# A change to a kernel

A Trainium2 kernel in raw Bass. Each change is traced through the code before it is run; then its result is given, and at the end why.

## The inputs

From the reference program:

~~~python
D_MODEL = 1024
BATCH = 1
SEQ = 256
DEPTH = 1
DEC_BATCH = 8
DEC_SEQ = 8
PAST_LEN = 1024
PAGE_SIZE = 128
HEAD_DIM = 64
N_FOX_HEADS = 8
N_MOBA_HEADS = 8
FOX_WIDTH = N_FOX_HEADS * HEAD_DIM
MOBA_WIDTH = N_MOBA_HEADS * HEAD_DIM
IN_WIDTH = 3 * FOX_WIDTH + N_FOX_HEADS + 3 * MOBA_WIDTH
FOX_QBLOCK = 128
MOBA_BLOCK = 256
MOBA_TOPK = 3
MOBA_QCHUNK = 16
T5_BUCKETS = 32
T5_MAX_DIST = 128
N_GROUPS = 4
EXPERTS_PER_GROUP = 8
N_EXPERTS = N_GROUPS * EXPERTS_PER_GROUP
TOPK_IN_GROUP = 2
D_EXPERT = D_MODEL // 4
MOE_ROW_BLOCK = 128
RMS_EPS = 1e-6
kernel_name = 'hymba_fox_moba_hmoe_decode_step'
~~~

The reference program's inputs, by name, type and shape:

~~~text
x_prompt: float32 [1, 256, 1024]
x_sample: float32 [8, 8, 1024]
cache_fox_k: float32 [1, 80, 128, 8, 64]
cache_fox_v: float32 [1, 80, 128, 8, 64]
cache_fox_logf: float32 [1, 80, 128, 8]
cache_moba_k: float32 [1, 80, 128, 8, 64]
cache_moba_v: float32 [1, 80, 128, 8, 64]
page_table: int32 [8, 8]
c_prompt: float32 [1, 1024]
c_sample: float32 [8, 1024]
w_ada: float32 [1, 1024, 6144]
b_ada: float32 [1, 6144]
g_attn: float32 [1, 1024]
w_in: float32 [1, 1024, 3080]
b_forget: float32 [1, 8]
g_out_fox: float32 [1, 512]
g_out_moba: float32 [1, 512]
t5_bias: float32 [32, 8]
w_out: float32 [1, 1024, 1024]
g_ffn: float32 [1, 1024]
w_router_group: float32 [1, 1024, 4]
b_router_group: float32 [1, 4]
w_router_expert: float32 [1, 1024, 32]
b_router_expert: float32 [1, 32]
w1: float32 [1, 32, 1024, 256]
w3: float32 [1, 32, 1024, 256]
w2: float32 [1, 32, 256, 1024]
g_final: float32 [1024]
~~~

## The kernel

This version passes the check below. Parts that the changes do not touch are left out, as marked.

~~~python
from contextlib import ExitStack
import numpy as np
import concourse.bass as bass
from concourse import mybir
F32 = mybir.dt.float32
I32 = mybir.dt.int32
U32 = mybir.dt.uint32
ALU = mybir.AluOpType
ACT = mybir.ActivationFunctionType
AX = mybir.AxisListType
P = 128
D = 1024
KC = D // P
NP = 256
NB = 8
NQ = 8
NS = NB * NQ
NT = NP + NS
TILES = [(0, P), (P, P), (2 * P, NS)]
# ... lines 20 to 29 left out
NE = NG * EPG
DE = 256
FC = DE // P
BLK = 64
ASSIGN = 2 * NT
SORTED = ASSIGN + BLK
MAXOV = (ASSIGN - 1) // BLK
BUCKETS = 32
# ... lines 38 to 49 left out
NLATE = P
# ... lines 51 to 54 left out
def make_constants():
    c = np.zeros((P, NCONST + NEARLY + NLATE), np.float32)
    k, m = np.arange(P)[:, None], np.arange(P)[None, :]
    def put(name, v):
        a, b = CONST[name]
        c[:, a:b] = v
    put("ident", k == m)
    put("ones", 1.0)
    put("suf_lo", (k // 32 == m // 32) & (k > m))
    put("suf_page", k // 32 > m // 32)
    head, group, query = 2 * (m // 32) + m // 8 % 2, m // 16 % 2, m % 8
    put("pick", np.where(k < 64, (group == 0) & (k % 8 == head), (group == 1) & (k % 64 == 8 * head + query)))
    put("pick_own", (k < 64) & (k % 8 == query))
    seq = np.arange(NB)[None, :]
    put("of_seq", (k >= 64) | (k // 8 == seq))
    put("of_seq_own", (k < 64) & (k // 8 == seq))
    put("moba_neg", np.where(k // 16 % 2 == 1, NEG, 0.0))
    put("causal", np.where(np.arange(2 * P)[None, :] <= P + k, 0.0, NEG))
    j, q = np.arange(P)[:, None], np.arange(NS)[None, :]
    put("own_mask", np.where((j // NQ == q // NQ) & (q <= j), 0.0, NEG))
    put("neg_prefix", np.where((j // NQ == q // NQ) & (j <= q), -1.0, 0.0))
    put("before", k < m)
    put("block_no", np.array([[1, 2, 3, 4]]))
    put("iota32", np.arange(NE)[None, :])
    put("iota_ov", np.arange(MAXOV)[None, :])
    put("lane", k % 32)
    put("row_no", k % BLK)
# ... lines 82 to 88 stand in the diff
    half = BUCKETS // 2
    large = half + (np.log(np.maximum(dist, 1).astype(np.float32) / half) / np.float32(np.log(P / half))
                    * half).astype(np.int32)
    bucket = np.where(dist < half, dist, np.minimum(large, BUCKETS - 1))
# ... lines 93 to 96 left out
def trunk_kernel(nc, ins, outs):
# ... lines 98 to 105 left out
    scr_h = nc.dram_tensor("scr_h", (NT, D), F32).ap()
    scr_g = nc.dram_tensor("scr_g", (NSEQ, D), F32).ap()
    scr_y = nc.dram_tensor("scr_y", (ASSIGN + MAXOV * BLK, D), F32).ap()
    y_halves = scr_y[0:ASSIGN, :].rearrange("r (h n) -> (r h) n", h=2)
    with ExitStack() as ctx:
# ... lines 111 to 114 left out
        RS = 3
        SLOT = 8 * D
# ... lines 117 to 119 left out
        slot = [ring[:, i * SLOT:(i + 1) * SLOT] for i in range(RS)]
        eplace = [3, 2, 1, 0]
        eslot = [ring[:, i * ESLOT:(i + 1) * ESLOT] for i in eplace]
        work = sb("work", [P, 19456])
# ... lines 124 to 138 left out
        def const(name, rows=P):
            a, b = CONST[name]
            return cst[0:rows, a:b] if a < NCONST else early[0:rows, a - NCONST:b - NCONST]
# ... lines 142 to 157 left out
        def region(a, n):
            return work[:, a:a + n]
# ... lines 160 to 197 left out
        y_st = region(14848, D).rearrange("p (a n) -> p a n", a=2)
# ... lines 199 to 202 left out
        y_a = region(0, 3 * D).rearrange("p (t d) -> p t d", t=3)
        y_b3 = [region(3072, D), region(4096, D), region(17408, D)]
        small = sb("small", [P, 640])
# ... lines 206 to 214 left out
        rt = sb("rt", [P, 254])
# ... lines 216 to 228 left out
        wt = rt[:, 174:180].rearrange("p (a t) -> p a t", a=2)
        ids = rt[:, 180:186].rearrange("p (a t) -> p a t", a=2)
        poss = rt[:, 192:198].rearrange("p (a t) -> p a t", a=2)
        ss_f = rt[:, 198:201]
        ei8 = sb("ei8", [P, 3, 8], U32)
        posu = sb("posu", [P, 6], U32)
        y_row = sb("y_row", [P, NE], U32)
        row_tok = sb("row_tok", [P, ASSIGN // P], U32)
        NJ = ASSIGN // P
# ... lines 238 to 241 left out
        back_no = region(17264, NLATE)
        whole = region(17248, 6)
        frac = region(17254, 6)
        sel_e = small[:, 108:204].rearrange("p (t n) -> p t n", t=3)
        A = region(16064, 192).rearrange("p (a t n) -> p a t n", a=2, t=3)
        Asum = small[:, 204:300].rearrange("p (t n) -> p t n", t=3)
        rank = small[:, 300:396].rearrange("p (t n) -> p t n", t=3)
        tmp6 = region(15872, 192).rearrange("p (i n) -> p i n", i=6)
        tmp3 = small[:, 396:492].rearrange("p (t n) -> p t n", t=3)
        place_m = small[:, 492:588].rearrange("p (t n) -> p t n", t=3)
        cnt = p_half[:, 0:32]
        start = p_half[:, 32:64]
        extra = p_half[:, 64:96]
        ovb = p_half[:, 96:128]
        rowf = p_half[:, 128:160]
        ov_off = p_half[:, 160:192]
# ... lines 258 to 265 stand in the diff
        mr_s = [rstd[:, NP:], region(18176, NS)]
        e_sig = region(17408, DE).rearrange("p (a n) -> p a n", a=2)
# ... lines 268 to 273 stand in the diff
        assert MAXOV == 9
        ps = [ctx.enter_context(nc.psum_tensor(f"ps{i}", [P, 512], F32)) for i in range(8)]
        ring_in = [sem(f"ring_in{i}") for i in range(RS)]
        k_in = [sem(f"k_in{g}") for g in range(2)]
# ... lines 278 to 281 left out
        out_mm = sem("out_mm")
        table_in, cst_in, c_in, par_in, x_in, small_in = [sem(n) for n in (
            "table_in", "cst_in", "c_in", "par_in", "x_in", "small_in")]
        head_in = sem("head_in")
        y_in = [sem(f"y_in{t}") for t in range(3)]
        names = """fin_x fin_scaled v_row pool_set page_in c_exp ada_half ada_row mod_tp head_tp head_ev x_tp
# ... lines 288 to 293 left out
            lg_ready sel_rdy rank_mm tabs slot idx_mm idx h_out htok_tp htok_ev g2_tp g2_ev sort_tp
            sorted_a sorted_v h_mm h_exp hid hid_tp hid_t y_ev_a y_ev_v y_dma0 y_dma1 ov_in ov_hx ov_h ov_exp
            ov_hid zero_dma fin_sq fin_sqrt fin_v fin_out r_a""".split()
        S = {n: sem(n) for n in names}
# ... lines 298 to 302 left out
        FIRST = HELD + 1
# ... lines 304 to 310 left out
        PROJ = ([(True, 2, j * P, j) for j in range(8)]
# ... lines 312 to 314 left out
        def proj_evac(r):
            transposed, _, _, d = PROJ[r]
# ... lines 317 to 339 left out
        OUT_ROUNDS = ([(m, 0, NP) for m in range(4)] + [(m, 0, NT) for m in range(4, KC)]
# ... lines 341 to 344 left out
        def _(sp):
            sp.dma_start(c_row[0:1, :], c_prompt).then_inc(c_in, 16)
            sp.dma_start(c_row[1:NSEQ, :], c_sample).then_inc(c_in, 16)
# ... lines 348 to 399 left out
            sp.wait_ge(S["sort_tp"], 2 * (ASSIGN // P))
# ... lines 401 to 407 left out
            def load_w2_dyn(e, k, inc):
                if W2_PARTS[k] == 1:
                    sp.dma_start(w2_of[k], expert_at(w2, e, "o (k p) n -> p (o k) n")).then_inc(inc, 16)
                else:
                    for f in range(FC):
                        sp.dma_start(w2_rows[k][f], w2[0, bass.ds(e, 1), f * P:(f + 1) * P, :]
# ... lines 414 to 417 left out
            with sp.Fori(0, (NE - HELD - 2) // HELD) as turn:
                for k in range(HELD):
# ... lines 420 to 423 left out
                    sp.wait_ge(out_mm, turn * HELD + k + 1)
                    load_w2_dyn(e - 2, k, w2_in[k])
            for e in (NE - 2, NE - 1):
                sp.wait_ge(out_mm, e - HELD + 1)
                load_w2(e, place(e)[0])
            sp.wait_ge(out_mm, 26 + 1)
            sp.wait_ge(c_in, 48)
            sp.dma_start(g_prompt, scr_g[0:1, :].partition_broadcast(P).rearrange("p o n -> p (o n)")
                         ).then_inc(par_in, 16)
            sp.dma_start(g_sample[0:NS, :], bass.AP(scr_g.tensor, D, [[D, NB], [0, NQ], [1, D]])
# ... lines 434 to 440 stand in the diff
                    e = sp.value_load(ov_i[0:1, bass.ds(i + MAXOV, 1)], min_val=0, max_val=NE - 1)
# ... lines 442 to 447 stand in the diff
        @block.gpsimd
        def _(pool):
            nc.gpsimd.memset(page_no[:], 0).then_inc(S["pool_set"], 1)
            zeros = work[0:BLK, 9216:9216 + D]
            nc.gpsimd.memset(zeros, 0.0).then_inc(S["pool_set"], 1)
# ... lines 453 to 459 left out
            pool.wait_ge(S["pool_set"], 1)
# ... lines 461 to 467 left out
            pool.indirect_dma_start(logf_pages, None, cache_fox_logf[0].rearrange("r t h -> r (t h)"),
                                    bass.IndirectOffsetOnAxis(page_no[:, 0:1], 0)).then_inc(S["logf_in"], 16)
# ... lines 470 to 478 left out
            pool.wait_ge(S["pool_set"], 2)
            pool.dma_start(scr_y[ASSIGN:, :].rearrange("(j p) d -> p j d", p=BLK),
                           zeros.unsqueeze(1).broadcast_to([BLK, MAXOV, D])).then_inc(S["zero_dma"], 16)
# ... lines 482 to 508 left out
            def load_values(p):
# ... lines 510 to 513 left out
                for g in range(2):
                    load_rows(cache_v[g], slot[1 + p % 2][:, 4096 * g:4096 * g + 4096], p, v_in[p % 2])
# ... lines 516 to 526 left out
            pool.dma_start(back_no, consts[:, NCONST + NEARLY:]).then_inc(small_in, 16)
            for t, (t0, n) in enumerate(TILES):
                pool.wait_ge(S["htok_ev"], 6 + 2 * t)
                pool.dma_start(scr_h[t0:t0 + n, :], h_tok[0:n, t, :]).then_inc(S["h_out"], 16)
            pool.wait_ge(S["idx"], 1)
            pool.wait_ge(S["h_out"], 16 * 3)
            for j in range(NJ):
                pool.indirect_dma_start(h_rows[:, j, :], None, scr_h, bass.IndirectOffsetOnAxis(row_tok[:, j:j + 1], 0)
                                        ).then_inc(rows_in[j][0], 16)
            pool.wait_ge(S["sorted_a"], ASSIGN // P)
            pool.wait_ge(S["sorted_v"], ASSIGN // P)
            pool.wait_ge(S["tabs"], 1)
            def block_columns(e, par, first=False):
                r = pool.value_load(start_i[0:1, bass.ds(e, 1)], min_val=0, max_val=ASSIGN)
                if not first:
                    pool.wait_ge(S["h_mm"], e - 1)
                nc.gpsimd.tensor_copy(h_cur[:, par], h_sort[:, :, bass.ds(r, BLK)]).then_inc(S["hx"], 1)
# ... lines 544 to 572 stand in the diff
            act.dma_start(x_tok[0:NS, 2, :], x_sample.rearrange("b i d -> (b i) d")).then_inc(x_in, 16)
            at = 0
            for v, n in ((b_ada, 48), (g_attn, 8), (g_ffn, 8), (g_out_fox, 4), (g_out_moba, 4)):
                act.dma_start(par_row[at:at + n, :], v[0].rearrange("(a p) -> a p", p=P)).then_inc(par_in, 16)
# ... lines 577 to 579 left out
            for k in range(0, KC, 2):
                act.wait_ge(S["x_tp"], k + 1)
                nc.scalar.copy(xT[:, k, :], ps[k % 4][:, 0:NT]).then_inc(S["x_ev_a"], 1)
# ... lines 583 to 587 left out
            def ada_evac(m):
# ... lines 589 to 591 left out
                nc.scalar.copy(ada_row[m % 2], ps[6 + m % 2][:, 0:256]).then_inc(S["ada_row"], 1)
# ... lines 593 to 597 left out
            def proj_round(r):
                act.wait_ge(S["proj_mm"], r + 1)
                if r == SAMPLE_VALUES[0]:
                    (d0, s0), (d1, s1) = sample_values(r)
                    nc.scalar.copy(d0, s0)
                    nc.scalar.copy(d1, s1).then_inc(S["proj_a"], 1)
# ... lines 604 to 664 left out
            def prompt_turned(n):
# ... lines 666 to 668 left out
                nc.scalar.copy(pr_pt[:, n % 2, :], ps[4 + n % 2][:, 0:384]).then_inc(S["pr_pt"], 1)
# ... lines 670 to 675 left out
            for p in range(9):
# ... lines 677 to 682 left out
                if p == 5:
                    set_queries(1)
                    nc.scalar.copy(k_own[:, 0:PC, :], qkT[:, PC:2 * PC, NP:])
                    nc.scalar.copy(k_own[:, PC:, :], qkT[:, 3 * PC:4 * PC, NP:]).then_inc(S["q_set"], 1)
            def pick(p):
                nc.scalar.activation(pick_b[p % 2], const("pick"), ACT.Copy, scale=const("of_seq")[:, p:p + 1])
                nc.scalar.activation(pick_own_b[p % 2], const("pick_own", NS), ACT.Copy,
                                     scale=const("of_seq_own", NS)[:, p:p + 1]).then_inc(S["pick_set"], 1)
            def turned_keys(p, j0, j1):
                for j in range(j0, j1, 2):
                    act.wait_ge(S["kt_tp"], 16 * p + j + 1)
                    dst, src = key_evac(p, j)
                    nc.scalar.copy(dst, src).then_inc(S["kt_a"], 1)
# ... lines 696 to 705 left out
            def pair_turned(p):
# ... lines 707 to 711 left out
                nc.scalar.copy(p_own, ps[4][0:NS, 0:P]).then_inc(S["p_ev"], 1)
# ... lines 713 to 748 left out
            for r, (k, t0, t1) in enumerate(OUT_ROUNDS):
                act.wait_ge(S["wo_done"], r + 1)
                nc.scalar.activation(sq[:, k, t0:t1], xT[:, k, t0:t1], ACT.Square).then_inc(S["sq2"], 1)
# ... lines 752 to 761 left out
            for r in range(12):
                act.wait_ge(S["htok_tp"], r + 1)
                dst, src = tok_evac(r)
                nc.scalar.copy(dst, src).then_inc(S["htok_ev"], 1)
# ... lines 766 to 770 left out
            for hf in range(2):
                nc.scalar.copy(g2_row[:, 512 * hf:512 * hf + 512], ps[hf][0:NSEQ, :]).then_inc(S["g2_ev"], 1)
            act.wait_ge(S["g2_ev"], 2)
            act.dma_start(scr_g, g2_row).then_inc(c_in, 16)
# ... lines 775 to 778 left out
            def block_exp(e, par, hidden_full, done):
                act.wait_ge(hidden_full, e + 1)
                nc.scalar.activation(e_sig[:, par, :], ps[par][:, 0:P], ACT.Exp, scale=-1.0).then_inc(done, 1)
            def block_turned(e, par):
                act.wait_ge(S["hid_tp"], e + 1)
                nc.scalar.copy(hid_t[:, par, :, :], ps[6][:, 0:P].rearrange("p (f t) -> p f t", f=FC)
                               ).then_inc(S["hid_t"], 1)
            def block_y_act(par, before, done):
                act.wait_ge(out_mm, done)
                if before is not None:
                    act.wait_ge(S[f"y_dma{par}"], before * 16)
                nc.scalar.copy(y_st[0:BLK, par, :], ps[2 + par][0:BLK, :]).then_inc(S["y_ev_a"], 1)
            def store_overflow(i):
                act.wait_ge(S["y_ev_a"], i + NE + 1)
                act.wait_ge(S["y_ev_v"], i + NE + 1)
                for hf in range(2):
                    act.dma_start(scr_y[bass.ds(i * BLK + ASSIGN, BLK), 512 * hf:512 * hf + 512],
                                  y_st[BLK * hf:BLK * hf + BLK, 0, :]).then_inc(S["y_dma0"], 16)
            block_exp(0, 0, S["h_mm"], S["h_exp"])
            def act_step(e):
                block_exp(e, e % 2, S["h_mm"], S["h_exp"])
                block_turned(e - 1, (e - 1) % 2)
                if e >= 2:
                    block_y_act(e % 2, e // 2 - 1 if e >= 4 else None, e - 1)
            for e in range(1, FIRST):
                act_step(e)
            with act.Fori(0, TURNS) as turn:
                for k in range(HELD):
                    e = turn * HELD + FIRST + k
                    par = (FIRST + k) % 2
                    block_exp(e, par, S["h_mm"], S["h_exp"])
                    block_turned(e - 1, 1 - par)
                    block_y_act(par, turn * (HELD // 2) + (FIRST + k) // 2 - 1, e - 1)
            for e in range(LAST, NE):
# ... lines 813 to 819 stand in the diff
                    block_exp(i, 0, S["ov_h"], S["ov_exp"])
                    block_turned(i + NE, 0)
                    act.wait_ge(S["y_dma0"], i * 32 + 16 * (NE // 2))
                    act.wait_ge(out_mm, i + NE + 1)
                    nc.scalar.copy(y_st[0:BLK, 0, :], ps[2][0:BLK, :]).then_inc(S["y_ev_a"], 1)
                    store_overflow(i)
            def final_scale(t):
                n = TILES[t][1]
                act.wait_ge(y_in[t], 32)
                nc.scalar.activation(y_a[0:n, t, :], y_a[0:n, t, :], ACT.Copy, scale=wt[0:n, 0, t:t + 1]
                                     ).then_inc(S["fin_scaled"], 1)
            def final_root(t):
                n = TILES[t][1]
                ss = ss_f[0:n, t:t + 1]
                act.wait_ge(S["fin_x"], t + 1)
                nc.scalar.activation(y_b3[t][0:n, :], x_tok2[0:n, t, :], ACT.Square, accum_out=ss
# ... lines 836 to 841 stand in the diff
                    final_root(t - 1)
            final_root(2)
            act.wait_ge(S["fin_v"], 2)
# ... lines 845 to 852 left out
        def _(v):
            chain = [0]
            def link(ins):
                chain[0] += 1
                ins.then_inc(S["vl"], 1)
                v.wait_ge(S["vl"], chain[0])
            tt, ts, stt = nc.vector.tensor_tensor, nc.vector.tensor_scalar, nc.vector.scalar_tensor_tensor
# ... lines 860 to 862 left out
            link(ts(c_sig, c_sig, 1.0, None, ALU.add))
# ... lines 864 to 866 left out
            bias_rows = work[0:H, 17408:17408 + WROW]
            nc.vector.memset(bias_rows, NEG).then_inc(S["t5_ev"], 1)
            for k in range(1, KC, 2):
                v.wait_ge(S["x_tp"], k + 1)
                nc.vector.tensor_copy(xT[:, k, :], ps[k % 4][:, 0:NT]).then_inc(S["x_ev_v"], 1)
# ... lines 872 to 874 left out
            def inv_rms(dst, src, n):
                ts(dst, src, 1.0 / n, EPS, ALU.mult, ALU.add).then_inc(S["var_done"], 1)
# ... lines 877 to 905 left out
            for k in range(KC):
                a, b = [modT[:, m * KC + k, 0:1] for m in (MOD_SCALE1, MOD_SHIFT1)]
                ts(hT[:, k, 0:NP], hT[:, k, 0:NP], a, b, ALU.mult, ALU.add).then_inc(S["h_done"], 1)
            v.wait_ge(cst_in, 16)
            v.wait_ge(table_in, 16)
            for a in range(4):
                rows = slice(32 * a, 32 * a + 32)
                ts(v_row[rows, :], tables[rows, :].rearrange("p (g a) -> p g a", a=4)[:, :, a], float(PAGE // 4),
                   const("lane")[rows, :], ALU.mult, ALU.add).then_inc(S["v_row"], 1)
            def proj_round(r):
# ... lines 916 to 922 left out
                ts(dst, src, scale, None, ALU.mult).then_inc(S["proj_v"], 1)
# ... lines 924 to 931 left out
            nc.vector.tensor_copy(lfT[:, NT // 2:], ps[4][32:32 + H, 0:NT // 2]).then_inc(S["fg_v"], 1)
            v.wait_ge(S["fg_v"], 1)
            link(ts(lfT[:], lfT[:], bfg[:, 0:1], None, ALU.add))
            stt(az, lfT[:], -1.0, lfT[:], ALU.mult, ALU.max).then_inc(S["fg_v"], 1)
# ... lines 936 to 940 left out
            ts(ez, ez, 1.0, None, ALU.add).then_inc(S["fg_v"], 1)
# ... lines 942 to 1018 left out
            def prompt_max(n):
# ... lines 1020 to 1030 left out
                ts(pr_m[:, n % 4, :], pr_m[:, n % 4, :], -1.0, None, ALU.mult).then_inc(S["pr_max"], 1)
            def prompt_norm(n):
# ... lines 1033 to 1035 left out
                ts(pr_p[n % 4][1], pr_p[n % 4][1], pr_l[:, n % 4, 1:2], None, ALU.mult).then_inc(S["pr_norm"], 1)
# ... lines 1037 to 1060 left out
            def pair_bias(p):
# ... lines 1062 to 1078 left out
                ts(bias5, pen5, top1, None, ALU.subtract).then_inc(S["bias_set"], 1)
# ... lines 1080 to 1085 left out
            def pair_scaled(p):
# ... lines 1087 to 1089 left out
                ts(o_nat, ps[3][:, 0:2 * P], inv1, None, ALU.mult).then_inc(S["o_set"], 1)
# ... lines 1091 to 1100 left out
            for p in range(NB):
# ... lines 1102 to 1116 left out
                if p < 2:
                    v.wait_ge(S["ossq"], p + 1)
                    ts(mr_p[p], ps[5][:, 0:NP], 1.0 / W, EPS, ALU.mult, ALU.add).then_inc(S["var_done"], 1)
                pair_scaled(p)
            pair_output(NB - 1)
            for g in range(2):
                v.wait_ge(S["ossq_s"], g + 1)
                ts(mr_s[g], ps[g][:, 0:NS], 1.0 / W, EPS, ALU.mult, ALU.add).then_inc(S["var_done"], 1)
# ... lines 1125 to 1133 left out
            def out_round(r):
                m, t0, t1 = OUT_ROUNDS[r]
# ... lines 1136 to 1155 left out
            ts(rstd[:, 0:NP], ps[0][:, 0:NP], 1.0 / D, EPS, ALU.mult, ALU.add).then_inc(S["var_done"], 1)
# ... lines 1157 to 1164 left out
            ts(rstd[:, NP:], ps[1][:, 0:NS], 1.0 / D, EPS, ALU.mult, ALU.add).then_inc(S["var_done"], 1)
# ... lines 1166 to 1188 left out
            tt(tex.unsqueeze(2), em8[:, :, 1:2], em8[:, :, 0:1], ALU.subtract).then_inc(S["lg_ready"], 1)
            link(nc.vector.tensor_copy(ids, ei8[:, :, 0:2].rearrange("p t a -> p a t")))
            link(tt(A.rearrange("p a t n -> p (a t) n"), const("iota32").unsqueeze(1).broadcast_to([P, 6, NE]),
                    ids.rearrange("p a t -> p (a t)").unsqueeze(2).broadcast_to([P, 6, NE]), ALU.is_equal))
            link(nc.vector.memset(A[NS:, :, 2, :], 0.0))
            tt(Asum, A[:, 0], A[:, 1], ALU.add).then_inc(S["sel_rdy"], 1)
# ... lines 1195 to 1197 left out
            link(tt(start, start, ps[2][:, 96:128], ALU.subtract))
            link(tt(place_m, rank_ps, start.unsqueeze(1).broadcast_to([P, 3, NE]), ALU.add))
            link(stt(tmp6.rearrange("p (a t) n -> p a t n", a=2), A, 1.0 / P,
                     place_m.unsqueeze(1).broadcast_to([P, 2, 3, NE]), ALU.mult, ALU.mult))
            link(nc.vector.tensor_reduce(frac, tmp6, AX.X, ALU.add))
            link(tt(past, frac.unsqueeze(2).broadcast_to([P, 6, NJ + 1]),
                    const("iota32")[:, 0:NJ + 1].unsqueeze(1).broadcast_to([P, 6, NJ + 1]), ALU.is_ge))
            link(nc.vector.tensor_reduce(whole, past, AX.X, ALU.add))
            link(tt(in_tile, past[:, :, 0:NJ], past[:, :, 1:NJ + 1], ALU.subtract))
            link(tt(frac, frac, whole, ALU.subtract))
            v.wait_ge(small_in, 16 * 7)
            tt(tok_in.rearrange("p (a t) j -> p a t j", a=2), in_tile.rearrange("p (a t) j -> p a t j", a=2),
               const("tok_no").unsqueeze(1).unsqueeze(3).broadcast_to([P, 2, 3, NJ]), ALU.mult)
            tt(at_col, back_no.unsqueeze(1).broadcast_to([P, 6, P]),
               frac.unsqueeze(2).broadcast_to([P, 6, P]), ALU.is_equal).then_inc(S["slot"], 1)
            link(nc.vector.tensor_copy(rank, rank_ps))
            link(nc.vector.tensor_copy(cnt, ps[2][:, 96:128]))
            v.wait_ge(S["idx_mm"], 1)
            nc.vector.tensor_copy(row_tok[:], ps[3][:, 0:NJ]).then_inc(S["idx"], 1)
            link(ts(extra, cnt, float(BLK), None, ALU.is_gt))
            for m in range(2, NT // BLK):
                link(stt(extra, cnt, float(BLK * m), extra, ALU.is_gt, ALU.add))
            link(nc.vector.tensor_tensor_scan(ovb, ones32, extra, 0.0, ALU.mult, ALU.add))
# ... lines 1221 to 1231 stand in the diff
            link(tt(tmp3, tmp3, ov_off.unsqueeze(1).broadcast_to([P, 3, NE]), ALU.mult))
            link(tt(place_m, tmp3, rank, ALU.add))
            link(tt(place_m, place_m, start.unsqueeze(1).broadcast_to([P, 3, NE]), ALU.add))
# ... lines 1235 to 1241 stand in the diff
            link(tt(wt[:, 1, :], wt[:, 1, :], gsum, ALU.mult))
            link(nc.vector.reciprocal(wt[:, 0, :], wt[:, 1, :]))
            link(tt(wt[:, 1, :], wt[:, 0, :], tex, ALU.mult))
            for j in range(NJ):
                v.wait_ge(S["sort_tp"], 2 * j + 2)
# ... lines 1247 to 1266 stand in the diff
                steps = [lambda: ts(s, s, 1.0, None, ALU.add), lambda: nc.vector.reciprocal(s, s),
                         lambda: tt(s, s, a, ALU.mult), lambda: tt(hid[:, par, :], s, b, ALU.mult)]
                for i, st in enumerate(steps):
                    if i:
                        v.wait_ge(hid_sig, e * 4 + i)
                    st().then_inc(hid_sig, 1)
            def block_y(par, before, done):
                v.wait_ge(out_mm, done)
                if before is not None:
                    v.wait_ge(S[f"y_dma{par}"], before * 16)
                nc.vector.tensor_copy(y_st[BLK:, par, :], ps[2 + par][BLK:, :]).then_inc(S["y_ev_v"], 1)
            def dve_step(e):
                hidden(e, e % 2, S["h_exp"], S["hid"])
                if e >= 2:
# ... lines 1281 to 1286 stand in the diff
                    hidden(e, (FIRST + k) % 2, S["h_exp"], S["hid"])
                    block_y((FIRST + k) % 2, turn * (HELD // 2) + (FIRST + k) // 2 - 1, e - 1)
# ... lines 1289 to 1295 stand in the diff
                    v.wait_ge(S["ov_h"], i + 1)
                    hidden(i, 0, S["ov_exp"], S["ov_hid"])
                    v.wait_ge(out_mm, i + NE + 1)
                    v.wait_ge(S["y_dma0"], i * 32 + 16 * (NE // 2))
                    nc.vector.tensor_copy(y_st[BLK:, 0, :], ps[2][BLK:, :]).then_inc(S["y_ev_v"], 1)
            v.wait_ge(par_in, 16 * 8)
            def final_sum(t):
                n = TILES[t][1]
                a, b, x = y_a[0:n, t, :], y_b3[t][0:n, :], x_tok2[0:n, t, :]
                v.wait_ge(S["fin_scaled"], t + 1)
                link(stt(a, b, wt[0:n, 1, t:t + 1], a, ALU.mult, ALU.add))
                link(tt(a, a, g_of[t][0:n, :], ALU.mult))
                tt(x, x, a, ALU.add).then_inc(S["fin_x"], 1)
            def final_norm(t):
                n = TILES[t][1]
# ... lines 1311 to 1314 left out
                stt(x, x, ss_f[0:n, t:t + 1], gfin[0:n, :], ALU.mult, ALU.mult).then_inc(S["fin_v"], 1)
# ... lines 1316 to 1321 left out
        def _(pe):
            mm, tp = nc.tensor.matmul, nc.tensor.transpose
            pe.wait_ge(cst_in, 16)
            pe.wait_ge(c_in, 32)
# ... lines 1326 to 1374 left out
            tp(ps[5][:, 0:72], par_row, const("ident", 72)[:, 0:72]).then_inc(S["head_tp"], 1)
# ... lines 1376 to 1382 left out
            def forget_gate():
# ... lines 1384 to 1389 left out
                mm(ps[7][0:H, 0:REV + FWD], t5[:], dist_oh, start=True, stop=True).then_inc(S["t5_mm"], 1)
            def key_rows(r):
                g, t = r // 3, r % 3
                t0, n = TILES[t]
# ... lines 1394 to 1440 left out
            def proj_round(r):
# ... lines 1442 to 1448 left out
                for k in range(KC):
# ... lines 1450 to 1459 left out
                    else:
                        t0, n = TILES[d[1]]
# ... lines 1462 to 1618 left out
            mm(ps[2][:, 64:68], pick_b[0], tab_sum, start=True, stop=True).then_inc(S["cb_mm"], 1)
# ... lines 1620 to 1638 left out
            def out_round(r):
                m, t0, t1 = OUT_ROUNDS[r]
# ... lines 1641 to 1669 left out
            def tok_turn(r):
                which, t, hf = TOK_ROUNDS[r]
                src = (xT, hT)[which]
                t0, n = TILES[t]
                if r >= 4:
                    pe.wait_ge(S["htok_ev"], r - 3)
                for c in range(4):
                    last = tp(ps[4 + r % 4][0:n, c * P:(c + 1) * P], src[:, 4 * hf + c, t0:t0 + n], ident)
# ... lines 1678 to 1681 left out
            for k in range(KC):
                pe.wait_ge(S["h2_prompt"], k + 1)
                for t, (t0, n) in enumerate(TILES[0:2]):
                    mm(ps[1 + t][0:n, 0:36], hT[:, k, t0:t0 + n], wr[:, k, :], start=(k == 0), stop=(k == KC - 1))
            pe.wait_ge(S["h2_normed"], KC + 1)
            for k in range(KC):
                last = mm(ps[3][0:NS, 0:36], hT[:, k, NP:], wr[:, k, :], start=(k == 0), stop=(k == KC - 1))
# ... lines 1689 to 1692 left out
            mm(ps[2][:, 0:96], const("before"), Asum, start=True, stop=False)
            mm(ps[2][:, 32:96], ones, Asum[:, 0:2, :], start=False, stop=False)
            mm(ps[2][:, 64:96], ones, Asum[:, 0, :], start=False, stop=True)
            for t in range(3):
                last = mm(ps[2][:, 96:128], ones, Asum[:, t, :], start=(t == 0), stop=(t == 2))
# ... lines 1698 to 1700 left out
                last = tp(ps[k // 4][0:NSEQ, k % 4 * P:(k % 4 + 1) * P], gate2[:, k, :], ident)
            last.then_inc(S["g2_tp"], 1)
            pe.wait_ge(S["g2_ev"], 2)
            pe.wait_ge(S["slot"], 1)
# ... lines 1705 to 1710 stand in the diff
                    pe.wait_ge(S["sorted_a"], j - 1)
                    pe.wait_ge(S["sorted_v"], j - 1)
                for hf in range(2):
                    for k in range(4):
# ... lines 1715 to 1717 left out
            def block_hidden(k, par, done):
                w = w13_of[k]
                for c in range(KC):
                    for f in range(FC):
                        o = ps[par][BLK * f:BLK * f + BLK, 0:DE].rearrange("t (a n) -> t a n", a=2)
                        last = mm(o, h_cur[:, par, c, :], w[:, c, f], start=(c == 0), stop=(c == KC - 1))
                last.then_inc(done, 1)
            def block_turn(par):
                tp(ps[6][:, 0:P], hid[:, par, :], ident).then_inc(S["hid_tp"], 1)
            def block_out(k, par, freed):
                for f in range(FC):
                    for hf in range(2):
                        last = mm(ps[2 + par][BLK * hf:BLK * hf + BLK, :], hid_t[:, par, f, :],
                                  w2_rows[k][f][:, 512 * hf:512 * hf + 512], start=(f == 0), stop=(f == FC - 1))
                last.then_inc(freed, 1)
            def step_hidden(e, par, k, used):
# ... lines 1734 to 1737 left out
                block_hidden(k, par, S["h_mm"])
            def step_out(e, par, k, used):
                pe.wait_ge(S["hid_t"], e + 1)
                pe.wait_ge(w2_in[k], used * 16 * W2_PARTS[k])
                if not (isinstance(e, int) and e < 2):
                    pe.wait_ge(S["y_ev_a"], e - 1)
                    pe.wait_ge(S["y_ev_v"], e - 1)
                block_out(k, par, out_mm)
            def step_turn(e, par):
                pe.wait_ge(S["hid"], e * 4 + 4)
                if not (isinstance(e, int) and e < 1):
                    pe.wait_ge(S["hid_t"], e)
                block_turn(par)
            def pe_step(e):
                step_hidden(e, e % 2, *place(e))
                step_turn(e - 1, (e - 1) % 2)
# ... lines 1754 to 1758 left out
            with pe.Fori(0, TURNS) as turn:
                for k in range(HELD):
                    e = turn * HELD + FIRST + k
                    par = (FIRST + k) % 2
                    step_hidden(e, par, *place_in_turn(turn, k))
                    step_turn(e - 1, 1 - par)
# ... lines 1765 to 1772 stand in the diff
            nov = pe.value_load(nov_i[0:1, 0:1], min_val=0, max_val=MAXOV)
            with pe.If(nov > 0):
                with pe.Fori(0, nov) as i:
                    pe.wait_ge(S["ov_in"], i * 48 + 48)
# ... lines 1777 to 1781 left out
                    pe.wait_ge(S["y_ev_a"], i + NE)
                    pe.wait_ge(S["y_ev_v"], i + NE)
                    block_out(0, 0, out_mm)
# ... lines 1785 to 1792 left out
def kernel(**inputs):
# ... lines 1794 to 1800 left out
    outs = [nc.dram_tensor(f"out_{i}", s, F32, kind="ExternalOutput").ap() for i, s in enumerate(_OUTS)]
# ... lines 1802 to 1804 left out
~~~

## The check

Each version is built for the chip and then run in the instruction-level simulator with its race detector on. The run must end, and the outputs must be finite and agree with the reference within bounds. A version can fail by a data race, a semaphore race, a deadlock, NaN or inf, wrong values, a read of memory that it has not written, or a refusal by the build. The simulator fills memory that was never written with NaN and refuses most reads of bytes that still belong to an earlier tile.

## Change 1, to the kernel above

~~~diff
--- before.py
+++ after.py
@@ -82,7 +82,7 @@
     tok = P * np.arange(3)[None, :] + k
     put("tok_no", np.where(tok < NT, tok, 0))
     put("back_no", (m - P) / P)
-    put("row_half", 2 * (k % BLK) + k // BLK)
+    put("row_half", k // BLK)
     return c
 def make_distance_onehot():
     dist = np.concatenate([REV - 1 - np.arange(REV), np.arange(FWD)])
@@ -258,8 +258,12 @@
         ones32 = p_half[:, 192:224]
         ov_hi = rt[0:1, 202:234]
         ov_tab = rt[0:1, 234:252].rearrange("p (a n) -> p a n", a=2)
-        ov_a = work[0:1, 14848:14848 + MAXOV * NE].rearrange("p (j n) -> p j n", j=MAXOV)
-        ov_b = work[0:1, 14848 + MAXOV * NE:14848 + 2 * MAXOV * NE].rearrange("p (j n) -> p j n", j=MAXOV)
+        ov_a = small[0:1, 0:MAXOV * NE].rearrange("p (j n) -> p j n", j=MAXOV)
+        ov_b = small[0:1, MAXOV * NE:2 * MAXOV * NE].rearrange("p (j n) -> p j n", j=MAXOV)
+        ranks = rt[:, 42:48]
+        at_rank = region(16384, 6 * BLK).rearrange("p (i m) -> p i m", i=6)
+        row_val = region(16768, 192).rearrange("p (a t n) -> p a t n", a=2, t=3)
+        y_last = region(15872, 512)
         sq_early = [region(17408, NP), region(17408 + NP, NP), small[:, 0:NP], small[:, NP:2 * NP]]
         root_load = small[:, 639:640]
         mr_p = [rstd[:, 0:NP], region(17920, NP)]
@@ -268,6 +272,7 @@
         hid = region(17408 + DE, DE).rearrange("p (a n) -> p a n", a=2)
         hid_t = region(17920, 2 * FC * BLK).rearrange("p (a f t) -> p a f t", a=2, f=FC)
         eps_col = rt[:, 253:254]
+        ov_mark = rt[:, 252:253]
         start_i = sb("start_i", [1, NE], I32)
         ov_i = sb("ov_i", [1, 2 * MAXOV], I32)
         nov_i = sb("nov_i", [1, 1], I32)
@@ -434,7 +439,7 @@
                          ).then_inc(par_in, 16)
             sp.dma_start(gfin, g_final.rearrange("(o d) -> o d", o=1).partition_broadcast(P)
                          .rearrange("p o n -> p (o n)")).then_inc(par_in, 16)
-            sp.wait_ge(S["tabs"], 2)
+            sp.wait_ge(S["tabs"], 3)
             nov = sp.value_load(nov_i[0:1, 0:1], min_val=0, max_val=MAXOV)
             with sp.If(nov > 0):
                 with sp.Fori(0, nov) as i:
@@ -442,6 +447,12 @@
                     sp.wait_ge(out_mm, i + NE)
                     load_w13_dyn(e, 0, S["ov_in"])
                     load_w2_dyn(e, 0, S["ov_in"])
+                sp.wait_ge(out_mm, nov + NE)
+            for par in range(2):
+                sp.wait_ge(S[f"y_dma{par}"], 16 * NE // 2)
+            for t, (t0, n) in enumerate(TILES):
+                sp.dma_start(y_a[0:n, t, :], scr_y[t0:t0 + n, :]).then_inc(y_in[t], 16)
+                sp.dma_start(y_b3[t][0:n, :], scr_y[NT + t0:NT + t0 + n, :]).then_inc(y_in[t], 16)
             sp.wait_ge(S["out_fox"], 16 * 8)
             sp.wait_ge(S["out_moba"], 16 * 6)
             sp.wait_ge(S["fin_out"], 16 * 3)
@@ -544,29 +555,37 @@
             def store_block(e):
                 pool.wait_ge(S["y_ev_a"], e + 1)
                 pool.wait_ge(S["y_ev_v"], e + 1)
-                pool.indirect_dma_start(y_halves, bass.IndirectOffsetOnAxis(y_row[:, e:e + 1], 0), y_st[:, e % 2, :],
+                pool.indirect_dma_start(y_halves, bass.IndirectOffsetOnAxis(y_row[:, e:e + 1], 0),
+                                        y_last if e == NE - 1 else y_st[:, e % 2, :],
                                         None, bounds_check=2 * ASSIGN - 1, oob_is_err=False
                                         ).then_inc(S[f"y_dma{e % 2}"], 16)
             for e in range(NE):
                 block_columns(e, e % 2, e < 2)
+                if e == 4:
+                    pool.wait_ge(S["tabs"], 2)
                 if e >= 4:
                     store_block(e - 4)
             for e in range(NE - 4, NE):
                 store_block(e)
-            for par in range(2):
-                pool.wait_ge(S[f"y_dma{par}"], 16 * NE // 2)
-            pool.wait_ge(S["tabs"], 2)
+            pool.wait_ge(S["tabs"], 3)
             nov = pool.value_load(nov_i[0:1, 0:1], min_val=0, max_val=MAXOV)
             with pool.If(nov > 0):
+                for par in range(2):
+                    pool.wait_ge(S[f"y_dma{par}"], 16 * NE // 2)
                 with pool.Fori(0, nov) as i:
                     r = pool.value_load(ov_i[0:1, bass.ds(i, 1)], min_val=0, max_val=ASSIGN)
                     nc.gpsimd.tensor_copy(h_cur[:, 0], h_sort[:, :, bass.ds(r, BLK)]).then_inc(S["ov_hx"], 1)
                     pool.wait_ge(S["y_dma0"], i * 32 + 16 * (NE // 2) + 32)
-            for t, (_, n) in enumerate(TILES):
-                for a, y in enumerate((y_a[0:n, t, :], y_b3[t][0:n, :])):
-                    pool.indirect_dma_start(y, None, scr_y,
-                                            bass.IndirectOffsetOnAxis(posu[0:n, 3 * a + t:3 * a + t + 1], 0)
-                                            ).then_inc(y_in[t], 16)
+                for t, (_, n) in enumerate(TILES):
+                    pool.wait_ge(y_in[t], 32)
+                    for a, y in enumerate((y_a[0:n, t, :], y_b3[t][0:n, :])):
+                        pool.indirect_dma_start(y, None, scr_y,
+                                                bass.IndirectOffsetOnAxis(posu[0:n, 3 * a + t:3 * a + t + 1], 0),
+                                                bounds_check=ASSIGN + MAXOV * BLK - 1, oob_is_err=False
+                                                ).then_inc(y_in[t], 16)
+                for t in range(3):
+                    pool.wait_ge(y_in[t], 64)
+            nc.gpsimd.memset(ov_mark, 0.0).then_inc(S["pool_set"], 1)
         @block.scalar
         def _(act):
             act.dma_start(x_tok[:, 0:2, :], x_prompt[0].rearrange("(t p) d -> p t d", p=P)).then_inc(x_in, 16)
@@ -813,7 +832,8 @@
                 act_step(e)
             block_turned(NE - 1, 1)
             block_y_act(0, NE // 2 - 1, NE - 1)
-            block_y_act(1, NE // 2 - 1, NE)
+            act.wait_ge(out_mm, NE)
+            nc.scalar.copy(y_last[0:BLK, :], ps[3][0:BLK, :]).then_inc(S["y_ev_a"], 1)
             nov = act.value_load(nov_i[0:1, 0:1], min_val=0, max_val=MAXOV)
             with act.If(nov > 0):
                 with act.Fori(0, nov) as i:
@@ -836,6 +856,7 @@
                                      ).then_inc(S["fin_sq"], 1)
                 act.wait_ge(S["fin_sq"], t + 1)
                 nc.scalar.activation(ss, ss, ACT.Sqrt, scale=1.0 / D, bias=eps_col[0:n, :]).then_inc(S["fin_sqrt"], 1)
+            act.wait_ge(S["pool_set"], 3)
             for t in range(3):
                 final_scale(t)
                 if t:
@@ -1221,11 +1242,16 @@
             link(nc.vector.tensor_copy(ov_hi, ovb[0:1, :]))
             link(tt(ovb, ovb, extra, ALU.subtract))
             link(nc.vector.tensor_copy(start_i[:], start[0:1, :]))
-            link(ts(rowf, cnt, const("row_no"), float(2 * ASSIGN), ALU.is_le, ALU.mult))
-            link(stt(rowf, start, 2.0, rowf, ALU.mult, ALU.add))
-            link(ts(rowf, rowf, const("row_half"), None, ALU.add))
-            link(nc.vector.tensor_copy(y_row[:], rowf))
             nc.vector.memset(h_sort[:, :, ASSIGN:], 0.0).then_inc(S["tabs"], 1)
+            link(tt(tmp6.rearrange("p (a t) n -> p a t n", a=2), A, rank.unsqueeze(1).broadcast_to([P, 2, 3, NE]),
+                    ALU.mult))
+            link(nc.vector.tensor_reduce(ranks, tmp6, AX.X, ALU.add))
+            link(ts(ranks, ranks, 1.0 / P, -1.0, ALU.mult, ALU.add))
+            for a in range(2):
+                stt(row_val[:, a], const("tok_no").unsqueeze(2).broadcast_to([P, 3, NE]), float(a * NT), A[:, a],
+                    ALU.add, ALU.mult)
+            tt(at_rank, back_no[:, 0:BLK].unsqueeze(1).broadcast_to([P, 6, BLK]),
+               ranks.unsqueeze(2).broadcast_to([P, 6, BLK]), ALU.is_equal).then_inc(S["slot"], 1)
             link(ts(ov_off, ovb, float(BLK), float(ASSIGN - BLK), ALU.mult, ALU.add))
             link(tt(ov_off, ov_off, start, ALU.subtract))
             link(ts(tmp3, rank, float(BLK), None, ALU.is_ge))
@@ -1235,7 +1261,8 @@
             for a in range(2):
                 link(tt(tmp3, A[:, a], place_m, ALU.mult))
                 link(nc.vector.tensor_reduce(poss[:, a, :], tmp3, AX.X, ALU.add))
-            link(nc.vector.tensor_copy(posu[:].rearrange("p (a t) -> p a t", a=2), poss))
+            link(ts(ranks, poss.rearrange("p a t -> p (a t)"), float(ASSIGN), 4096.0, ALU.is_lt, ALU.mult))
+            link(tt(posu[:], poss.rearrange("p a t -> p (a t)"), ranks, ALU.add))
             v.wait_ge(S["r_a"], 2)
             link(nc.vector.reduce_sum(gsum, gex, AX.X))
             link(ts(wt[:, 1, :], tex, 1.0, None, ALU.add))
@@ -1247,20 +1274,26 @@
                 nc.vector.tensor_copy(h_sort[:, 4:8, j * P:(j + 1) * P],
                                       ps[2 * (j % 2) + 1][:, :].rearrange("p (k n) -> p k n", k=4)
                                       ).then_inc(S["sorted_v"], 1)
-            v.wait_ge(c_in, 48)
+            v.wait_ge(S["idx_mm"], 2)
+            link(ts(rowf, cnt, const("row_no"), float(2 * ASSIGN), ALU.is_le, ALU.mult))
+            link(stt(rowf, ps[3][:, 32:64], 2.0, rowf, ALU.mult, ALU.add))
+            ts(y_row[:], rowf, const("row_half"), None, ALU.add).then_inc(S["tabs"], 1)
             jb = const("iota_ov", 1).unsqueeze(2).broadcast_to([1, MAXOV, NE])
-            link(tt(ov_a, ovb[0:1, :].unsqueeze(1).broadcast_to([1, MAXOV, NE]), jb, ALU.is_le))
-            link(tt(ov_b, ov_hi.unsqueeze(1).broadcast_to([1, MAXOV, NE]), jb, ALU.is_gt))
-            link(tt(ov_a, ov_a, ov_b, ALU.mult))
-            link(tt(ov_b, ov_a, const("iota32", 1).unsqueeze(1).broadcast_to([1, MAXOV, NE]), ALU.mult))
-            link(nc.vector.tensor_reduce(ov_tab[:, 1, :], ov_b, AX.X, ALU.add))
-            link(tt(ov_b, jb, ovb[0:1, :].unsqueeze(1).broadcast_to([1, MAXOV, NE]), ALU.subtract))
-            link(ts(ov_b, ov_b, float(BLK), float(BLK), ALU.mult, ALU.add))
-            link(tt(ov_b, ov_b, start[0:1, :].unsqueeze(1).broadcast_to([1, MAXOV, NE]), ALU.add))
-            link(tt(ov_b, ov_b, ov_a, ALU.mult))
-            link(nc.vector.tensor_reduce(ov_tab[:, 0, :], ov_b, AX.X, ALU.add))
-            link(nc.vector.tensor_copy(ov_i[:], ov_tab.rearrange("p a n -> p (a n)")))
-            nc.vector.tensor_copy(nov_i[:], ov_hi[:, NE - 1:NE]).then_inc(S["tabs"], 1)
+            def overflow_tables(part):
+                if part == 0:
+                    link(tt(ov_a, ovb[0:1, :].unsqueeze(1).broadcast_to([1, MAXOV, NE]), jb, ALU.is_le))
+                    link(tt(ov_b, ov_hi.unsqueeze(1).broadcast_to([1, MAXOV, NE]), jb, ALU.is_gt))
+                    link(tt(ov_a, ov_a, ov_b, ALU.mult))
+                    link(tt(ov_b, ov_a, const("iota32", 1).unsqueeze(1).broadcast_to([1, MAXOV, NE]), ALU.mult))
+                    link(nc.vector.tensor_reduce(ov_tab[:, 1, :], ov_b, AX.X, ALU.add))
+                else:
+                    link(tt(ov_b, jb, ovb[0:1, :].unsqueeze(1).broadcast_to([1, MAXOV, NE]), ALU.subtract))
+                    link(ts(ov_b, ov_b, float(BLK), float(BLK), ALU.mult, ALU.add))
+                    link(tt(ov_b, ov_b, start[0:1, :].unsqueeze(1).broadcast_to([1, MAXOV, NE]), ALU.add))
+                    link(tt(ov_b, ov_b, ov_a, ALU.mult))
+                    link(nc.vector.tensor_reduce(ov_tab[:, 0, :], ov_b, AX.X, ALU.add))
+                    link(nc.vector.tensor_copy(ov_i[:], ov_tab.rearrange("p a n -> p (a n)")))
+                    nc.vector.tensor_copy(nov_i[:], ov_hi[:, NE - 1:NE]).then_inc(S["tabs"], 1)
             def hidden(e, par, exp_sig, hid_sig):
                 v.wait_ge(exp_sig, e + 1)
                 a, b, s = ps[par][:, 0:P], ps[par][:, P:2 * P], e_sig[:, par, :]
@@ -1281,6 +1314,8 @@
                     block_y(e % 2, e // 2 - 1 if e >= 4 else None, e - 1)
             for e in range(FIRST):
                 dve_step(e)
+                if e < 2:
+                    overflow_tables(e)
             with v.Fori(0, TURNS) as turn:
                 for k in range(HELD):
                     e = turn * HELD + FIRST + k
@@ -1289,7 +1324,8 @@
             for e in range(LAST, NE):
                 dve_step(e)
             block_y(0, NE // 2 - 1, NE - 1)
-            block_y(1, NE // 2 - 1, NE)
+            v.wait_ge(out_mm, NE)
+            nc.vector.tensor_copy(y_last[BLK:, :], ps[3][BLK:, :]).then_inc(S["y_ev_v"], 1)
             nov = v.value_load(nov_i[0:1, 0:1], min_val=0, max_val=MAXOV)
             with v.If(nov > 0):
                 with v.Fori(0, nov) as i:
@@ -1705,6 +1741,12 @@
             for i in range(6):
                 last = mm(ps[3][:, 0:NJ], at_col[:, i, :], tok_in[:, i, :], start=(i == 0), stop=(i == 5))
             last.then_inc(S["idx_mm"], 1)
+            pe.wait_ge(S["slot"], 2)
+            for half in range(2):
+                for i in range(6):
+                    last = mm(ps[3][BLK * half:BLK * half + BLK, 32:64], at_rank[:, i, :],
+                              row_val[:, i // 3, i % 3, :], start=(i == 0), stop=(i == 5))
+            last.then_inc(S["idx_mm"], 1)
             for j in range(ASSIGN // P):
                 pe.wait_ge(rows_in[j][0], rows_in[j][1] + 16)
                 if j >= 2:
@@ -1765,8 +1807,8 @@
                     step_out(e - 2, par, *place_in_turn(turn, k, 2))
             for e in range(LAST, NE):
                 pe_step(e)
+            step_turn(NE - 1, 1)
             step_out(NE - 2, 0, *place(NE - 2))
-            step_turn(NE - 1, 1)
             step_out(NE - 1, 1, *place(NE - 1))
             pe.wait_ge(S["y_ev_a"], NE)
             pe.wait_ge(S["y_ev_v"], NE)
~~~

### Trace

**Step 1. The hunks in order.**
- `row_half` changes from `2 * (k % BLK) + k // BLK` to `k // BLK`.
- `ov_a` and `ov_b` move to `small` 0..576. New names are `ranks` (rt 42..48), `at_rank` (work 16384..16768), `row_val` (work 16768..16960), `y_last` (work 15872..16384) and `ov_mark` (rt 252).
- SP waits `tabs` 3, and it loads `y_a` and `y_b3` from `scr_y` rows by plain DMA.
- Pool: `store_block` uses `y_last` for the last block, waits `tabs` 2 at e=4, and gathers only if nov > 0. A memset then raises `pool_set` to 3.
- ACT: the last block's half goes to `y_last`, and the final part waits `pool_set` 3.
- DVE: the old `y_row` lines go, `ranks`, `row_val` and `at_rank` are built, and `slot` gets a second increment. `posu` gains 4096 for places below ASSIGN.
- DVE: `v.wait_ge(c_in, 48)` is replaced. `y_row` is computed after the sort loop from `ps[3][:, 32:64]`. The overflow tables are split over e=0 and e=1, and the last half goes to `y_last`.
- PE: a second index product goes into ps[3] columns 32..64, and the last turn moves before `step_out(NE - 2)`.

**Step 2. Is the rank equality exact?** `back_no[:, 0:BLK]` holds (m-128)/128, and `ranks` becomes rank/128 - 1. Both are exact in fp32. For tokens 64..127 of tile 2, `link(nc.vector.memset(A[NS:, :, 2, :], 0.0))` makes A zero, so `ranks` is -1 and matches m=0. There `row_val` is also zero, so nothing is added. The sum over six i gives at (m, n) the value tok + a*320 of the assignment with rank m in expert n.

**Step 3. Is the new product legal and ordered?** lhsT is [128, 64], rhs is [128, 32] and the output is 64 partitions from 0 or 64. Each half opens with `start=(i == 0)` on its own two quadrants. The bits of columns 0..5 are cleared, but their group ended at `idx_mm` 1, and DVE had copied `row_tok` before the second `slot` increment. PE waits `slot` 2. The two `row_val` writes carry no increment of their own, and `at_rank` after them does. They are three DVE instructions back to back on a strict FIFO engine whose next operation starts after the pipe empties, so this is accepted here.

**Step 4. Who keeps ps[3] columns 32..64 until DVE reads them?** The PE order is the second product, `last.then_inc(S["idx_mm"], 1)`, then `for j in range(ASSIGN // P)` with the sort transposes. The printed DVE reader gives the banks: `ps[2 * (j % 2) + 1][:, :].rearrange("p (k n) -> p k n", k=4)`.
- j=0: ps[1], all 512 columns.
- j=1: ps[3], all 512 columns.
- j=2: ps[1].
- j=3: ps[3] again.
- j=4: ps[1].

So the j=1 transposes fill ps[3] columns 0..511, including 32..64, on all 128 partitions. The question is whether DVE takes the row numbers before that.

**Step 5. Where DVE reads.** DVE runs `for j in range(NJ)`, with `v.wait_ge(S["sort_tp"], 2 * j + 2)` each trip. Only after j=4, with `sort_tp` at 10, does it reach `v.wait_ge(S["idx_mm"], 2)` and `stt(rowf, ps[3][:, 32:64], 2.0, rowf, ...)`. A left-out PE wait could not help: the read sits behind `sort_tp` 10, so every transpose, j=1 and j=3 included, must come first. Each transpose overwrites, and nothing restores the row numbers. The read is therefore ordered (no race or bank conflict), but it returns columns 32..64 of transposed activations from j=3.

**Step 6. What `y_row` then holds.** `rowf` is 2*h + (0 or 1280), plus `row_half` of 0 or 1, with h a normalised activation of order one. In place of 2*(tok + a*320) + half, active rows get indices such as 0, 1, 2 and 3, or whatever a negative value converts to. Skipped rows land near 1280, on either side of the bound 1279. The indices of the stores for all 32 experts point to a handful of rows at the ends, or are dropped by `bounds_check=2 * ASSIGN - 1, oob_is_err=False`.

**Step 7. The consumer.** SP does `sp.dma_start(y_a[0:n, t, :], scr_y[t0:t0 + n, :])` and the same for rows 320..639. The printed writers of rows 0..639 are only the `store_block` scatters; the zero fill covers `scr_y[ASSIGN:, :]`. With step 6, most of those rows, for example 100 or 400, were never written and hold the simulator's NaN. ACT scales `y_a` by `wt`, and DVE adds it into `x_tok2`. If nov = 0 no gather repairs any row.

**Step 8. Could this deadlock first?** `tabs` goes 1 (memset), 2 (`y_row`), 3 (`nov_i`). Pool waits 2 at e=4 and DVE reaches it before `hidden(0)`. The tables come at e=0 and 1, before anyone waits 3. The last PE turn needs `hid` 128 and `hid_t` 31, which ACT supplies by `block_turned(30)` in step 31. ACT's `block_turned(31)` precedes `block_y_act(0, ...)`, so it does not depend on the moved `step_out`. `pool_set` reaches 3 after the two early memsets and the new one. No cycle.

**Step 9. Memory of the moved names.** `y_last` overlies `tmp6` and A, whose readers end before block 31. `ov_a` and `ov_b` overlie `rank`, `tmp3` and `place_m`, all finished before e=0. `y_b3[2]` overlies `e_sig`, `hid` and `hid_t`. SP loads it only after both `y_dma` reach 256, and after `out_mm` nov + 32 with overflow. The homes of `p_half` and `g2_row` are left out. If `g2_row` lies at 14848, the dropped `c_in` wait could expose its DMA, which the printed lines do not settle.

**Step 10. Overflow side.** Places at or above 640 stay, and lower ones become at least 4096, above bound 1215, so they are skipped. With nov > 0 the plain load would read rows of overflowed assignments that nobody wrote before the gather replaces them. Whether the inputs overflow is not known.

**Step 11. Weighing.** The certain fault on every schedule is the overwrite of ps[3] columns 32..64 by the j=1 and j=3 transposes before DVE reads them. Its first visible effect should be scrambled scatter rows, then SP loading never-written `scr_y` rows, so NaN is expected in the final stage. A report as a read of unwritten memory is the near alternative, and finite wrong values are less likely. The possible `g2_row` race ranks below. The forecast is a failure by NaN.

Verdict before the run: it produces NaN or inf (chance of passing: 4 in 100).

### Result

The version failed with a data race.

~~~text
RaceCondition: Single-core race (core 0)
WRITE(work) without proper synchronization with prior op READ(work) that updates c_in to 48, but this WRITE only waited on c_in >= 32. The prior op is SDMA packets on HWDGE queue of Activation (qActDynamicHW) engines 0,1,2,3,4,5,6,7,8 (#23 on engine 0).
Prior Instruction I-1836 : ACT DMACopy wait:S[g2_ev]>=2 out=[dt.float32@scr_g_set:[[1024, 9], [1, 1024]]] in=[dt.float32@work_set+14848:[[19456, 9], [1, 1024]]] queue=qActDynamicHW mode=Copy oob_is_err=True cce_op=AluOpType.bypass single_packet=False ant_dge_precooked=True  update:S[c_in]+=16
Current Instruction I-1858 : ACT TensorCopy wait:S[out_mm]>=1 out=[dt.float32@work_set+14848:[[19456, 64], [1, 512]]] in=[dt.float32@ps2_set:[[512, 64], [1, 512]]]  update:S[y_ev_a]++1
~~~

## Trying a fix

Step 9's open case is settled: I-1836 reads work+14848 and raises c_in to 48, and I-1858 writes there knowing only 32. ACT, the writer, needs the wait that DVE lost. Step 5's overwrite remains: DVE must read ps[3] early, and PE must hold j=1 until tabs 2.

~~~diff
--- before.py
+++ after.py
@@ -814,4 +814,5 @@
                     act.dma_start(scr_y[bass.ds(i * BLK + ASSIGN, BLK), 512 * hf:512 * hf + 512],
                                   y_st[BLK * hf:BLK * hf + BLK, 0, :]).then_inc(S["y_dma0"], 16)
+            act.wait_ge(c_in, 48)
             block_exp(0, 0, S["h_mm"], S["h_exp"])
             def act_step(e):
@@ -1264,4 +1265,8 @@
             link(ts(ranks, poss.rearrange("p a t -> p (a t)"), float(ASSIGN), 4096.0, ALU.is_lt, ALU.mult))
             link(tt(posu[:], poss.rearrange("p a t -> p (a t)"), ranks, ALU.add))
+            v.wait_ge(S["idx_mm"], 2)
+            link(ts(rowf, cnt, const("row_no"), float(2 * ASSIGN), ALU.is_le, ALU.mult))
+            link(stt(rowf, ps[3][:, 32:64], 2.0, rowf, ALU.mult, ALU.add))
+            ts(y_row[:], rowf, const("row_half"), None, ALU.add).then_inc(S["tabs"], 1)
             v.wait_ge(S["r_a"], 2)
             link(nc.vector.reduce_sum(gsum, gex, AX.X))
@@ -1275,8 +1280,4 @@
                                       ps[2 * (j % 2) + 1][:, :].rearrange("p (k n) -> p k n", k=4)
                                       ).then_inc(S["sorted_v"], 1)
-            v.wait_ge(S["idx_mm"], 2)
-            link(ts(rowf, cnt, const("row_no"), float(2 * ASSIGN), ALU.is_le, ALU.mult))
-            link(stt(rowf, ps[3][:, 32:64], 2.0, rowf, ALU.mult, ALU.add))
-            ts(y_row[:], rowf, const("row_half"), None, ALU.add).then_inc(S["tabs"], 1)
             jb = const("iota_ov", 1).unsqueeze(2).broadcast_to([1, MAXOV, NE])
             def overflow_tables(part):
@@ -1750,4 +1751,6 @@
             for j in range(ASSIGN // P):
                 pe.wait_ge(rows_in[j][0], rows_in[j][1] + 16)
+                if j == 1:
+                    pe.wait_ge(S["tabs"], 2)
                 if j >= 2:
                     pe.wait_ge(S["sorted_a"], j - 1)
~~~

ACT now knows that its scr_g DMA has read work+14848 before any y_st write. DVE forms y_row from ps[3] after idx_mm 2 and needs no sort transpose for it, so the PE wait at j=1 closes no cycle. The tabs counts stay 1, 2 and 3. The risks are left-out homes of rt and work names, and rows of scr_y that overflowed assignments leave unwritten before the plain load. Chance of passing: 77 in 100.

The patched version passed the check.

The pass confirms that ACT's own wait closes the reported race, which is a cure. The `ps[3]` hunks follow from the code, but no run tested them alone, nor was the patched version run on a chip. "DVE must read ps[3] early" is too strong: a product in another free bank would also do. The patch gives up overlap, since the j=1 transposes now wait for `y_row`. DVE's old place for the `c_in` wait would also serve.

## Why change 1 failed

The DMA page of the Trainium skill decides it: only the full completion count shows that a DMA has finished, and issue by ACT itself does not. Before the change DVE's `v.wait_ge(c_in, 48)` stood ahead of `hidden(0)`, and order ran through `hid` 4, `hid_t` and `out_mm` 1. On a chip nothing forbids overwriting gate rows still being read. The sort work in between makes it improbable; that was not run.

The trace in hindsight. Step 9 touched the cause: "If `g2_row` lies at 14848, the dropped `c_in` wait could expose its DMA", but left it unsettled, and step 11 ranked it low. The diff gave the clue. The removed wait stood directly before the first write to the old `ov_a` at 14848, and `c_in` reaches 48 only through the `scr_g` DMA, so its source very likely lay there. `y_st` starts there too, and no other printed wait for 48 precedes `out_mm` 1.

Steps 4 and 5 hold in the code, and the patched version removes that overwrite. Its NaN outcome was not run. Even so, the race comes at the first `y_st` write, long before the final loads, so step 11's order was wrong.

Step 3 leaned on the pipe emptying to cover the unsignalled `row_val` writes; the Trainium skill's VectorE page says that DRAIN is not a data-visibility fence.

To carry over. When a change moves a buffer away and drops the wait before its first write, list every other later writer of the old bytes, on other engines too, and find the chain that orders each of them after the DMA which that wait covered.
